# A change to a kernel

A Trainium2 kernel in raw Bass. Each change is traced through the code before it is run; then its result is given, and at the end why.

## The inputs

From the reference program:

~~~python
D_MODEL = 1024
BATCH = 1
SEQ = 512
DEPTH = 1
MLA_HEADS = 8
MLA_NOPE = 64
MLA_ROPE = 32
MLA_V = 64
MLA_Q_LORA = 512
MLA_KV_LORA = 256
DIL_HEADS = 8
DIL_HEAD_DIM = 64
DIL_PATTERNS = ((128, 1), (512, 4), (2048, 16))
DIL_WIDTH = DIL_HEADS * DIL_HEAD_DIM
MIX_WIDTH = MLA_HEADS * MLA_V + DIL_WIDTH
IN_COLS = MLA_Q_LORA + MLA_KV_LORA + MLA_ROPE + 3 * DIL_WIDTH
SPLITS = (MLA_Q_LORA,
          MLA_Q_LORA + MLA_KV_LORA,
          MLA_Q_LORA + MLA_KV_LORA + MLA_ROPE,
          MLA_Q_LORA + MLA_KV_LORA + MLA_ROPE + DIL_WIDTH,
          MLA_Q_LORA + MLA_KV_LORA + MLA_ROPE + 2 * DIL_WIDTH)
D_FF = 2816
CONV_WIDTH = 3
ROPE_THETA = 10000.0
EPS = 1e-6
Q_BLOCK = 128
NEG_INF = -1e30
N_META = 16
SSM_WIDTH = 1024
SSM_GROUP = 16
SSM_GROUPS = SSM_WIDTH // SSM_GROUP
SSM_STATE = 64
DT_MIN = 1e-3
DT_MAX = 1e-1
HGRN_WIDTH = 1024
HGRN_HEAD_DIM = 128
HGRN_HEADS = HGRN_WIDTH // HGRN_HEAD_DIM
HGRN_CHUNK = 16
_drawn_inputs = setup_inputs
def setup_inputs(seed=0):
    out = dict(first_inputs(seed))
    for name, value in second_inputs(seed + 1).items():
        if name != "x":
            out[name + "_2"] = value
    return out
def setup_inputs(seed=0):
    import zlib
    import numpy as np
    out = dict(_drawn_inputs(seed))
    spreads = {}
    factors = {'g_mix_norm': 8.0,
     'g_q_lat': 8.0,
     'g_kv_lat': 8.0,
     'g_mla_q_nope': 8.0,
     'g_mla_q_pe': 8.0,
     'g_mla_k_nope': 8.0,
     'g_mla_k_pe': 8.0,
     'g_dil_q': 8.0,
     'g_dil_k': 8.0,
     'g_ffn_norm': 2.914,
     'b_conv': 7.138,
     'mix_norm_g_2': 3.794,
     'ssm_lambda_re_2': 64.0,
     'ssm_lambda_im_2': 26.2,
     'ssm_log_dt_2': 27.784,
     'ssm_b_re_2': 36.216,
     'ssm_b_im_2': 36.768,
     'ssm_c_re_2': 37.024,
     'ssm_c_im_2': 36.824,
     'hgrn_norm_g_2': 26.353,
     'ffn_norm_g_2': 12.32,
     'conv_b_2': 25.539,
     'final_norm_g_2': 8.117}
    for name, (base, spread) in spreads.items():
        noise = np.random.default_rng([zlib.crc32(name.encode()), seed]).standard_normal(out[name].shape)
        drawn = base * np.exp(spread * noise) if base else spread * noise
        out[name] = __import__('jax').numpy.asarray(drawn.astype(out[name].dtype))
    for name, factor in factors.items():
        out[name] = (out[name] * factor).astype(out[name].dtype)
    return out
~~~

## The kernel

This version passes the check below. Parts that the changes do not touch are left out, as marked.

~~~python
from contextlib import ExitStack
import numpy as np
import concourse.bass as bass
from concourse import mybir
ALU = mybir.AluOpType
ACT = mybir.ActivationFunctionType
F32 = mybir.dt.float32
F32R = mybir.dt.float32r
I32 = mybir.dt.int32
P = 128
D = 1024
KD = D // P
# ... lines 13 to 19 left out
TB2 = -(-T2 // P)
# ... lines 21 to 25 left out
CK = 16
NCK = T2 // CK
NB32 = NCK // 2
NB64 = NCK // 4
HEADS = 8
HD = 64
RD = 32
QL, KVL = 512, 256
# ... lines 34 to 57 left out
def host_constants():
# ... lines 59 to 74 left out
    def count(delta):
        d = P * delta + qi - ki
# ... lines 77 to 83 left out
    misc = np.zeros((P, P))
    misc[:, 0], misc[:, 1] = inv64, inv32
    misc[:, 4:6] = p[:, None] // 64 == np.arange(2)[None]
    misc[:, 6:8] = p[:, None] // 32 == 2 * np.arange(2)[None]
    misc[:, 64:] = p[:, None] // 16 == 2 * (p[None, :64] // 16)
    return np.concatenate([ident, ones, misc, b64, b32, rot(64), rot(32)] + mla + dil + [chunk],
                          axis=1).astype(np.float32)
CONST = {n: i * P for i, n in enumerate(["ident", "ones", "misc", "b64", "b32", "r64", "r32", "mla", "_m1",
                                         "_m2", "_m3", "dil", "_d1", "_d2", "_d3", "chunk"])}
NCONST = len(CONST) * P
# ... lines 94 to 103 left out
class Plan:
    def __init__(self):
        self.load_of, self.free, self.full = [], [], []
# ... lines 107 to 109 left out
    def gemm(self, name, n, dmas=1):
        self.unit0[name], self.job0[name] = len(self.free), len(self.full)
        for i in range(n):
# ... lines 113 to 115 left out
            self.full.append(self.mark)
    def shared(self, name, units, jobs, dmas=1):
        self.unit0[name], self.job0[name] = len(self.free), len(self.full)
        self.full += [self.mark + 1 + j for j in range(jobs)]
# ... lines 120 to 123 left out
    def ahead(self, job):
        if job == 0:
            return []
        lo, hi = self.full[job - 2] if job > 1 else 0, self.full[job - 1]
# ... lines 128 to 136 left out
def make_plan():
# ... lines 138 to 155 left out
    p.shared("i0", 2, TB2)
    p.shared("i1", 2, TB2)
    p.gemm("ga", 8)
    p.shared("i2", 2, TB2)
    p.shared("i3", 2, TB2)
# ... lines 161 to 172 left out
def emit(nc, A, out):
    plan = make_plan()
    plan.close()
    ctx = ExitStack()
    with ctx:
        def sem(name):
            return ctx.enter_context(nc.semaphore(name))
        base = -(-nc.sbuf_base // 64) * 64
        end = nc.sbuf_usable_end
        def at(name, shape, off, dt=F32):
            n = 4 * int(np.prod(shape[1:]))
            assert base + off + n <= end, (name, base + off + n - end)
            return nc.alloc_sbuf_tensor_at(name, shape, dt, offset=base + off)
        cst = at("cst", [P, NCONST], 0)
# ... lines 187 to 205 left out
        SQO = o
        sq = at("sq", [P, 2, T2], o)
        o += 8 * T2
        RSO = o
# ... lines 210 to 216 left out
        qodd = at("qodd", [P, HEADS // 2, T1], ZREG)
        kodd = at("kodd", [P, HEADS // 2, T1], ZREG + 16384)
        o += 8 * KD * T2
        FREE = o
# ... lines 221 to 251 left out
        row = 4 * T2
# ... lines 253 to 256 left out
        uD = [at(f"uD{i}", [P, LC, NC5], MC + row * i) for i in range(4)]
        WC = [at(f"WC{i}", [P, BP, 2, (LC + 1) * SH], MC + 4608 * i) for i in range(2)]
        TT = [at("TT0", [P, 2 * BP, P], MC + 9216), at("TT1", [P, 2 * BP, P], SQO)]
        tw = at("tw", [P, BP, (LC + 1) * SH], MC + 13312)
        MD = FREE + 50688
# ... lines 262 to 280 left out
        braw = at("braw", [P, 2, PAIRS, SH], ZUO + 4096)
        s5row = at("s5row", [PAIRS, 3, P], ZUO + 8192)
        drow = at("drow", [SG, SH], ZUO + 9728)
        dtrow = at("dtrow", [PAIRS, 2], ZUO + 9792)
        u_dram = nc.dram_tensor("u_scratch", (KD, P, LC, NC5), F32, kind="Internal").ap()
        y_dram = nc.dram_tensor("y_scratch", (KD, P, LC, NC5), F32, kind="Internal").ap()
# ... lines 287 to 293 stand in the diff
        yalo = at("yalo", [P, KD, T2], FREE, F32R)
        QH = at("QH", [P, KD, T2], FREE + R8)
        yblo = at("yblo", [P, KD, T2], FREE + R8, F32R)
        KH = at("KH", [P, KD, T2], FREE + 2 * R8)
        ybhi = at("ybhi", [P, KD, T2], FREE + 2 * R8, F32R)
        Vt = at("Vt", [P, TB2, D], MD)
        yahi = at("yahi", [P, KD, T2], MD, F32R)
        ME = MD + 20480
        LF = at("LF", [P, KD, T2], ME)
        Sg = [at(f"Sg{i}", [P, NB64, P], ME + 8192 * i) for i in range(2)]
        mrg = at("mrg", [P, KD, T2], ME)
        ko = at("ko", [P, 4, P], ME + R8)
        sT = [at(f"sT{i}", [P, TB2, P], ME + R8 + 2048 + 2560 * i) for i in range(2)]
        ogt = [at(f"ogt{i}", [P, T2], ME + R8 + row * i) for i in range(4)]
        dec = at("dec", [P, KD, NCK], SQO)
        dec2 = at("dec2", [P, KD, NB32], SQO + 4 * KD * NCK)
        dpair = at("dpair", [P, KD, NB64, 2], SQO + 4 * KD * (NCK + NB32))
        dquad = at("dquad", [P, KD, NB64, 4], 4 * CONST["mla"] + row)
        kout = at("kout", [P, T2], RSO)
        gat = [at(f"gat{i}", [P, T2], ZUO + row * i) for i in range(2)]
        gtile = [at(f"gtile{i}", [P, T2], b) for i, b in enumerate((SQO, SQO + row, RSO))]
# ... lines 315 to 317 left out
        ps = ctx.enter_context(nc.psum_tensor("ps", [P, 8, 512], F32))
        def const(name, rows=P, n=P):
            return cst[0:rows, CONST[name]:CONST[name] + n]
        def col(name, k=0, rows=slice(0, P)):
# ... lines 322 to 331 left out
        def late_pair(ap):
            return ap.rearrange("p (c r t) -> p c r t", r=2, t=2 * CK)[:, :, 1, :]
        def second(ap):
            return ap.rearrange("p (c r t) -> p c r t", r=2, t=CK)[:, :, 1, :]
# ... lines 336 to 347 left out
        marks = sem("marks")
# ... lines 349 to 366 left out
                                                             sem("ghi_done"), sem("glo_done"))
        pads = sem("pads")
        s5_in, s5_turn, s5_vec, s5_bb = sem("s5_in"), sem("s5_turn"), sem("s5_vec"), sem("s5_bb")
        dt_wide = sem("dt_wide")
        s5_exp, s5_sin = sem("s5_exp"), sem("s5_sin")
# ... lines 372 to 378 stand in the diff
        scan_t, scan_u, scan_done, tt_zero = sem("scan_t"), sem("scan_u"), sem("scan_done"), sem("tt_zero")
        wc_done, k_mm, k_out, k_done, y_mm, y_done = (sem("wc_done"), sem("k_mm"), sem("k_out"), sem("k_done"),
                                                      sem("y_mm"), sem("y_done"))
        tt_in = [sem("tt_in0"), sem("tt_in1")]
        yT_in, gelu_done, yhi_done, ylo_done, ya_done = (sem("yT_in"), sem("gelu_done"), sem("yhi_done"),
                                                         sem("ylo_done"), sem("ya_done"))
        lb_in, lb_sig, lb_done = sem("lb_in"), sem("lb_sig"), sem("lb_done")
        lf_done, cum_done, ep_done, em_done, kin_done, dec_done = (
            sem("lf_done"), sem("cum_done"), sem("ep_done"), sem("em_done"), sem("kin_done"), sem("dec_done"))
        q32_done = sem("q32_done")
        rmask_done, xe_re, wc_re = sem("rmask_done"), sem("xe_re"), sem("wc_re")
        kout_done, kt_mm, ko_done = sem("kout_done"), sem("kt_mm"), sem("ko_done")
        gsc_mm, sT_done, dl_mm, st_done, o_mm, o_done = (sem("gsc_mm"), sem("sT_done"), sem("dl_mm"), sem("st_done"),
# ... lines 392 to 417 left out
        def wait_job_out(eng, n, i=None, step=4):
            eng.wait_ge(emptied[n % 2], plus(n // 2 + 1, i, step // 2))
# ... lines 420 to 449 left out
        def half(n, h):
            w = (T1 if n in (3, 6) else T3 if n == 5 else T2) // 2
            t0 = h * w + (SKIP if n == 5 else 0)
            return slice(t0, t0 + w)
        def job_half(n, h):
            return slice(0, HT2 - META) if n == 4 and h == 0 else slice(HT2 - META, T1) if n == 4 else half(n, h)
# ... lines 456 to 476 left out
        for name, n, t0, g, i0 in (("ql", 4, 14, -2, 0), ("kvl", 2, 12, -1, 0), ("dq", 4, 0, 0, 0), ("dk", 4, 4, 1, 0),
                                   ("qp", 2, 16, 2, 0), ("kpe", 1, 18, 2, 2), ("kn", 4, 12, 3, 0), ("qn01", 2, 8, 4, 0),
                                   ("qn23", 2, 10, 4, 2)):
            for j in range(n):
                RAW[plan.job0[name] + j] = (t0 + j, g, i0 + j)
# ... lines 482 to 484 left out
        J, U = plan.job0, plan.unit0
        SCAN_STEPS = NC5 - 2
        TS2 = [0, P, 2 * P, 3 * P, T2 - P]
        STEPS = [(kind, hp, i) for kind in ("dil", "mla") for hp in range(HEADS // 2) for i in range(QB)]
# ... lines 489 to 493 left out
        SUM_STEPS = [t for t in range(HEADS // 2 * QB, NS) if t % QB >= 2]
# ... lines 495 to 515 left out
        def unit_views(name, j):
            def whole(src, k=KD, c=P):
                return [(lambda s: s[:, 0:k * c].rearrange("p (k c) -> p k c", k=k), src)]
            if name in ("ql", "kvl"):
                c0 = (0 if name == "ql" else QL) + j * P
                return whole(w_in[:, :, c0:c0 + P])
# ... lines 522 to 524 left out
            if name in ("dq", "dk"):
                c0 = QL + KVL + RD + (0 if name == "dq" else 512) + j * P
                return whole(w_in[:, :, c0:c0 + P])
            if name == "dv":
                c0 = QL + KVL + RD + 1024
                return whole(w_in[:, 2 * j:2 * j + 2, c0:c0 + 512], 2, 512)
# ... lines 531 to 555 left out
        def ada_load(eng, a):
            if a in (16, 17):
                eng.wait_ge(mod_mm, 4)
            elif a in (24, 25):
# ... lines 560 to 563 left out
            elif a >= 16 + RING and a not in (34, 35):
# ... lines 565 to 568 left out
        def stage_free(eng, n, i=None, step=4):
            if n < NST:
                return
            eng.wait_ge(split_done, plus(plan.loads[n - NST][1] + 1, i, step))
# ... lines 573 to 583 left out
        def stream_rest(eng, n0, count, view):
# ... lines 585 to 587 left out
            with eng.Fori(0, count // 4 - 1) as i:
                for j in range(4):
                    n = n0 + j
                    eng.wait_ge(split_done, i * 4 + (plan.loads[n + 4 - NST][1] + 1))
# ... lines 592 to 595 left out
        def ffn_loads(eng, f):
            up, down = kpn(A[f["up"]][0]), kpn(A[f["down"]][0])
            for kind, c, n in FFN_ORDER:
                n0 = plan.w_load[U[f["key"] + kind + str(c)]]
                if f["g2"] is None and (kind, c) == ("down", 2):
                    eng.wait_ge(marks, plan.full[J[f["key"] + "up2"] + 11])
                    eng.dma_start(gfin[:, :], A["final_norm_g_2"].rearrange("(a d) -> a d", a=1).to_broadcast([P, D]))\
# ... lines 603 to 612 left out
        def _(sp):
            sp.dma_start(cst[:, 0:3 * P], A["consts"][:, 0:3 * P]).then_inc(s_cst, 16)
            for t in range(QB):
                sp.dma_start(xrow[:, t, :], A["x"][0, t * P:(t + 1) * P, :]).then_inc(s_xin, 16)
            def ada_block(u):
                r, half, kind = u // 4, u // 2 % 2, u % 2
                c0 = D * (1 - kind) + 256 * r
                if u >= 8:
                    sp.wait_ge(bulk_in[u % 8], 16)
                sp.dma_start(adab[:, u, :, :], w_ada[:, 4 * half:4 * half + 4, c0:c0 + 256]).then_inc(bulk_in[u % 8], 16)
# ... lines 623 to 634 left out
            sp.dma_start(cst[:, 3 * P:], A["consts"][:, 3 * P:]).then_inc(s_cst2, 16)
# ... lines 636 to 646 left out
            sp.wait_ge(marks, plan.full[J["dv"] + QB - 1])
# ... lines 648 to 654 left out
            for tiles in (HT[rope, 12:16, :], kodd[rope, :, :]):
                sp.dma_start(tiles, HT[0:RD, 18:19, :].to_broadcast([RD, 4, T1])).then_inc(rows_in, 16)
# ... lines 657 to 667 left out
            def weights(name, j):
                c0 = {"u": 0, "q": 1024, "f": 2048, "og": 4096, "ga": 5120, "gb": 6144}
# ... lines 670 to 739 left out
        def _(act):
            link = Chain(act, a_link)
            def split_hi(u, i=None, step=4):
                slot, value = plan.landed[plan.w_load[u]]
                act.wait_ge(landed[slot], plus(value, i, 16 * step // NST))
                if u >= NHL:
                    act.wait_ge(marks, plus(plan.free[u - NHL], i, step))
# ... lines 747 to 840 left out
            def raw(name, j, split=True):
# ... lines 842 to 845 left out
                act.wait_ge(marks, plan.full[job])
# ... lines 847 to 916 left out
            def value_out(name, j, V, split=True):
# ... lines 918 to 921 left out
                act.wait_ge(marks, plan.full[n])
# ... lines 923 to 992 left out
            def up_job(f, c, job0, pair0, i, j):
                T, job = f["T"], job0 + j
                act.wait_ge(marks, plus(plan.full[job], i, 4))
# ... lines 996 to 1001 left out
                if j % 2:
# ... lines 1003 to 1006 left out
                    if c == 2:
                        act.wait_ge(marks, plan.full[J[f["key"] + "down0"] + 7])
                    elif f["key"] != "b1":
                        act.wait_ge(marks, plan.full[J["b1down2"] + 7])
# ... lines 1011 to 1030 left out
            def u_job(j):
                n = J["u"] + j
                act.wait_ge(marks, plan.full[n])
# ... lines 1034 to 1041 left out
            def spilled(name, j, fn):
                n, m = J[name] + j, spill_no(name, j)
                act.wait_ge(marks, plan.full[n])
# ... lines 1045 to 1050 left out
            def value_job(c, j):
                n = J["i%d" % c] + j
                act.wait_ge(marks, plan.full[n])
                act.activation(Vt[:, j, c * 256:(c + 1) * 256], ps[:, 2 * (n % 2), 0:256], ACT.Copy)\
# ... lines 1055 to 1078 left out
            for c in range(2):
                for j in range(TB2):
# ... lines 1081 to 1092 left out
            def gate_log(h):
                act.wait_ge(hgate_in[h // 2], 16)
                act.activation(LF[:, h, :], KH[:, h, :], ACT.Ln, scale=gsc[:, 3, h:h + 1],
                               bias=gsc[:, 2, h:h + 1]).then_inc(lf_done, 1)
            def gate_exps(h):
                act.wait_ge(cum_done, h + 1)
                if h >= 2:
                    act.wait_ge(dec_done, h - 1)
# ... lines 1101 to 1104 left out
            for j in range(TB2):
# ... lines 1106 to 1110 left out
            for j in range(TB2):
                ahead("i3", j)
                gate_exps(j)
                value_job(3, j)
            for h in range(TB2, HEADS):
# ... lines 1116 to 1120 left out
            def heads_out(h):
                act.wait_ge(o_mm, h + 1)
                act.activation(QH[:, h, 0:256], ps[:, 4, 0:256], ACT.Copy)
                act.activation(QH[:, h, 256:T2], ps[:, 5, 0:272], ACT.Copy).then_inc(o_done, 1)
                act.wait_ge(o_done, h + 1)
                act.activation(KH[:, h, :], QH[:, h, :], ACT.Square).then_inc(osq_done, 1)
            act.wait_ge(yT_in, 16 * KD)
# ... lines 1128 to 1134 stand in the diff
                if h:
                    heads_out(h - 1)
                if 1 <= h <= 4:
                    for k in (2 * h - 2, 2 * h - 1):
                        act.activation(y5[:, k, :], y5[:, k, :], ACT.Gelu_apprx_tanh).then_inc(gelu_done, 1)
            act.wait_ge(marks, plan.full[J["gb"] + 7])
# ... lines 1141 to 1143 left out
            heads_out(HEADS - 1)
# ... lines 1145 to 1149 left out
            act.wait_ge(o_mm, HEADS)
            for j in range(8):
                ahead("glu", j)
                if j % 2:
                    for h in (j - 1, j):
                        act.wait_ge(ostat_mm, h + 1)
                        act.activation(wide(KH[:, h, :], T2), ps[:, 4 + 2 * (h % 2):6 + 2 * (h % 2), 0:HT2], ACT.Ln,
                                       scale=1.0 / P, bias=small[:, 0:1]).then_inc(oln_done, 1)
                n = J["glu"] + j
                act.wait_ge(marks, plan.full[n])
# ... lines 1160 to 1165 left out
            act.wait_ge(oln_done, HEADS)
            for j in range(8):
                ahead("sp", j)
                if j == 0:
                    for h in range(HEADS):
                        act.activation(KH[:, h, :], KH[:, h, :], ACT.Exp, scale=-0.5).then_inc(ors_done, 1)
                if 2 <= j < 6:
                    for h in (2 * j - 4, 2 * j - 3):
                        act.wait_ge(og_done, h + 1)
                        act.activation(ybhi[:, h, :], QH[:, h, :], ACT.Copy).then_inc(ybhi_done, 1)
            act.wait_ge(marks, plan.full[J["glu"] + 7])
# ... lines 1177 to 1203 left out
        def _(pe):
# ... lines 1205 to 1217 left out
            def gemm(name, j, x_hi, x_lo, T, ks=KD, i=None, fresh=None):
# ... lines 1219 to 1224 left out
                products(n, T, ks, lambda a, k: a[u % NHL][:, k * P:(k + 1) * P], x_hi, x_lo, fresh)\
                    .then_inc(marks, 1)
# ... lines 1227 to 1238 left out
            def scaled_turn(k):
                if k == 2:
                    pe.wait_ge(dve_setup, 3)
                elif k > 2:
# ... lines 1243 to 1262 left out
            def last_job(n, x_hi, x_lo, ks, between=None, behind=None):
# ... lines 1264 to 1267 left out
                for h in range(2):
# ... lines 1269 to 1276 left out
                    mm.then_inc(marks if h else half_mm, 1)
# ... lines 1278 to 1302 left out
            def first_pair(n, name):
# ... lines 1304 to 1308 left out
                for h in range(2):
                    c = half(n, h)
                    for k in range(KD):
                        pe.wait_ge(zlo_done, nbase[n] + KD * h + k + 1)
                        for j in range(2):
# ... lines 1314 to 1318 left out
                            if (h, k) == (1, KD - 1):
                                mm.then_inc(marks, 1)
# ... lines 1321 to 1330 left out
            def first_products(k, jobs):
                pe.wait_ge(zlo_done, k + 1)
                for j in jobs:
# ... lines 1334 to 1338 left out
                    if k == KD - 1:
                        mm.then_inc(marks, 1)
# ... lines 1341 to 1376 left out
            def tokens_out(name, units, jobs, xh, xl, ks, kw, starts=TS2, at={}):
                for j in range(jobs):
# ... lines 1379 to 1388 left out
                    mm.then_inc(marks, 1)
# ... lines 1390 to 1416 left out
            def several(name, j, ks, x):
# ... lines 1418 to 1420 left out
                products(n, T1, ks, lambda a, k: a[u % NHL][:, (ks * j + k) * P:(ks * j + k + 1) * P], *x)\
                    .then_inc(marks, 1)
# ... lines 1423 to 1461 left out
            def scores(q):
# ... lines 1463 to 1465 left out
                t, c = slice(i * P, (i + 1) * P), slice(0, (i + 1) * P)
                if q == NS // 2:
                    pe.wait_ge(rows_in, 128)
                for r in range(2):
                    if kind == "dil":
                        rows = slice(HD * r, HD * r + HD)
                        qh, kh = HT[rows, hp, t], HT[rows, 4 + hp, c]
                    elif r == 0:
# ... lines 1474 to 1631 left out
            def kernels(b):
# ... lines 1633 to 1638 left out
                for q in range(BP):
                    for c in range(2):
                        for g in range(2):
                            r = slice(SP * g, SP * g + SP)
# ... lines 1643 to 1645 left out
            def outputs(b):
# ... lines 1647 to 1650 left out
                for q in range(BP):
# ... lines 1652 to 1654 left out
                    for c in range(2):
                        for g in range(2):
                            r = slice(SP * g, SP * g + SP)
# ... lines 1658 to 1660 left out
            def value_jobs(c):
                name = "i%d" % c
                for j in range(TB2):
# ... lines 1664 to 1673 left out
                    mm.then_inc(marks, 1)
# ... lines 1675 to 1684 left out
                if b + 2 < NB5:
                    kernels(b + 2)
            value_jobs(2)
            value_jobs(3)
            def head_scores(h):
                pe.wait_ge(kin_done, h + 1)
                if h == 0:
                    pe.wait_ge(y_done, NB5)
                if h >= 2:
                    pe.wait_ge(o_done, h - 1)
                for b, t0 in enumerate(TS2):
                    w, q0 = (P, t0) if b < 4 else (CK, T2 - CK)
                    mm = pe.matmul(ps[:, 4 if b < 4 else 5, (b % 4) * P:(b % 4) * P + w], KH[:, h, t0:t0 + P],
                                   QH[:, h, q0:q0 + w], start=True, stop=True)
                mm.then_inc(gsc_mm, 1)
# ... lines 1700 to 1706 stand in the diff
            def head_second(h):
# ... lines 1708 to 1733 stand in the diff
                pe.wait_ge(st_done, NB64 * (h + 1))
                if h:
                    pe.wait_ge(o_done, h)
                def o_cols(t0, w):
                    return ps[:, 4, t0:t0 + w] if t0 < 256 else ps[:, 5, t0 - 256:t0 - 256 + w]
                for b in range(TB2):
                    w, q0 = (P, TS2[b]) if b < 4 else (CK, T2 - CK)
                    pe.matmul(o_cols(q0, w), Vt[:, b, h * P:(h + 1) * P], sT[h % 2][:, b, 0:w], start=True, stop=False,
                              skip_group_check=True)
                    for c in range(max(q0 // (4 * CK), 1), -(-(q0 + w) // (4 * CK))):
                        n = min(4 * CK, T2 - 4 * CK * c)
                        mm = pe.matmul(o_cols(4 * CK * c, n), Sg[h % 2][:, c - 1, :], QH[:, h, 4 * CK * c:4 * CK * c + n],
# ... lines 1746 to 1751 left out
            for h in range(HEADS):
                head_scores(h)
                if h:
                    head_keys(h)
                gate_job(2 * h)
                if h == 0:
# ... lines 1758 to 1770 stand in the diff
                if j % 2 == 0:
                    for h in (j, j + 1):
                        pe.wait_ge(osq_done, h + 1)
                        if h == 0:
                            pe.wait_ge(o_done, HEADS)
                        if h == 1:
                            pe.wait_ge(st_done, NB64 * HEADS)
                        if h >= 2:
                            pe.wait_ge(oln_done, h - 1)
                        for b, t0, t1 in halves(T2):
                            mm = pe.matmul(ps[:, 4 + 2 * (h % 2) + b, 0:HT2], const("ones"), KH[:, h, t0:t1],
# ... lines 1782 to 1792 left out
        def _(dve):
            link = Chain(dve, v_link)
            def split_lo(u, i=None, step=4):
                dve.wait_ge(hi_done, plus(u + 1, i, step))
                dve.tensor_tensor(wlo[u % NHL][:], stage[plan.w_load[u] % NST][:], whi[u % NHL][:].bitcast(F32),
                                  ALU.subtract).then_inc(split_done, 1)
            def residual_last(n, gate):
                job = J[RES[n]] + 7
                for h in range(2):
                    if h == 0:
                        dve.wait_ge(half_mm, n - 2)
                    else:
                        dve.wait_ge(marks, plan.full[job])
# ... lines 1806 to 1838 left out
            misc = cst[:, CONST["misc"]:CONST["misc"] + P]
            def table(w):
                a, r, t = tab[:, 2 * w, :], angt[:, 0, :], angt[:, 1, :]
                link(dve.tensor_scalar(r, posf[:, :], misc[:, w:w + 1], None, ALU.mult))
# ... lines 1843 to 1850 left out
            def column(r, k):
# ... lines 1852 to 1860 left out
                elif k < KD - 1:
# ... lines 1862 to 1864 left out
            def columns(r, k0, k1):
                for k in range(k0, k1):
# ... lines 1867 to 1951 left out
            def ahead(name, j):
                for u in plan.ahead(J[name] + j):
# ... lines 1954 to 2079 left out
            def residual(job, T, gate, m, i, base):
                dve.wait_ge(marks, plus(plan.full[job], i, 4))
# ... lines 2082 to 2103 left out
            def ffn(b):
# ... lines 2105 to 2107 left out
                for kind, c, n in FFN_ORDER:
# ... lines 2109 to 2134 left out
                    if b == 0 and (kind, c) == ("up", 2):
                        dve.wait_ge(s5_in, 16 * 22)
                        dve.tensor_copy(s5row[:, 2, :].rearrange("q (r p) -> q r p", r=2),
                                        dtrow[:, :].unsqueeze(2).to_broadcast([PAIRS, 2, SP])).then_inc(dt_wide, 1)
# ... lines 2139 to 2147 left out
            def rows_out(j):
                dve.wait_ge(ot_mm, j + 1)
                dve.tensor_tensor(orow[:, :, j * P:(j + 1) * P], ps[:, 6 + j % 2, :].rearrange("p (t d) -> p t d", d=P),
                                  gfin[:, j * P:(j + 1) * P].unsqueeze(1).to_broadcast([P, QB, P]), ALU.mult)\
# ... lines 2152 to 2185 left out
            def over_h(v):
                return v.unsqueeze(2).to_broadcast([P, PAIRS, SH])
# ... lines 2188 to 2197 left out
            def double(n):
                by = [Pw[:, c, n:n + 1, :].to_broadcast([P, n, PAIRS]) for c in range(2)]
# ... lines 2200 to 2203 left out
            def ssm_params(step):
# ... lines 2205 to 2215 left out
                elif step == 1:
# ... lines 2217 to 2227 left out
                elif step == 3:
# ... lines 2229 to 2245 left out
                elif step == 4:
# ... lines 2247 to 2250 left out
                elif step == 5:
                    product_im(BB[:, 1, :, :], *bb)
                elif step == 6:
# ... lines 2254 to 2259 left out
                elif step == 7:
# ... lines 2261 to 2263 left out
                elif step == 8:
# ... lines 2265 to 2270 left out
                elif step in (9, 11, 13):
                    xe_real(step // 2 - 4)
            def xe_real(b):
                q = slice(BP * b, BP * b + BP)
# ... lines 2275 to 2279 left out
                pw = [Pr[:, c, :, q].rearrange("p j q -> p q j").unsqueeze(3).to_broadcast(shape) for c in range(2)]
                bb = [BB[:, c, q, :].unsqueeze(2).to_broadcast(shape) for c in range(2)]
# ... lines 2282 to 2292 left out
            def wc_real(b):
                q = slice(BP * b, BP * b + BP)
# ... lines 2295 to 2302 left out
                pw = [Pw[:, c, :, q].rearrange("p j q -> p q j").unsqueeze(3).to_broadcast(shape) for c in range(2)]
                cc = [CC[:, c, q, :].unsqueeze(2).to_broadcast(shape) for c in range(2)]
# ... lines 2305 to 2308 left out
            def skip(b):
                shape = [SH, 2 * BP, SH]
                link(dve.tensor_tensor(dtmp[:, :, :], const("ident", SH, SH).unsqueeze(1).to_broadcast(shape),
                                       Dg[:, 8 * b:8 * b + 8].unsqueeze(2).to_broadcast(shape), ALU.mult))
# ... lines 2313 to 2316 left out
            def scan(j0, j1):
                for j in range(j0, min(j1, SCAN_STEPS)):
                    if j:
                        dve.wait_ge(scan_done, j)
                    dve.tensor_tensor(sc5[:, :, :, :], AA[:, :, :, :],
                                      S5[:, :, :, j + 1:j + 2].rearrange("p q c a -> p q (a c)").unsqueeze(2)
                                      .to_broadcast([P, PAIRS, 2, 2]), ALU.mult).then_inc(scan_t, 1)
# ... lines 2324 to 2351 left out
            for c in range(2):
                for j in range(TB2):
                    ahead("i%d" % c, j)
                    scan(52 + 2 * (TB2 * c + j), 54 + 2 * (TB2 * c + j))
# ... lines 2356 to 2363 left out
            def into_gates(h):
                dve.wait_ge(ep_done, h + 1)
                dve.wait_ge(qgate_in[h // 2], 16)
                link(dve.tensor_tensor(QH[:, h, :], QH[:, h, :], ex[h % 2][:, :], ALU.mult))
                link(dve.tensor_copy(dec[:, h, :], ex[h % 2][:, :].rearrange("p (c t) -> p c t", t=CK)[:, :, CK - 1]))
                pairs = dec[:, h, 0:NCK - 1].rearrange("p (c r) -> p c r", r=2)
                dve.tensor_tensor(dec2[:, h, :], pairs[:, :, 0], pairs[:, :, 1], ALU.mult).then_inc(dec_done, 1)
                dve.wait_ge(em_done, h + 1)
                dve.wait_ge(cum_done, h + 1)
                dve.tensor_tensor(KH[:, h, :], KH[:, h, :], LF[:, h, :], ALU.mult).then_inc(kin_done, 1)
            dve.wait_ge(rmask_done, 1)
            for j in range(TB2):
                ahead("i2", j)
            for h in range(HEADS):
                dve.wait_ge(lf_done, h + 1)
                link(dve.tensor_tensor_scan(LF[:, h, :], rmask[:, :], LF[:, h, :], 0.0, ALU.mult, ALU.add))
                dve.tensor_scalar(KH[:, h, :], KH[:, h, :], gsc[:, 0, h:h + 1], gsc[:, 3, h:h + 1], ALU.mult, ALU.add)\
                   .then_inc(cum_done, 1)
            for j in range(TB2):
                ahead("i3", j)
            for h in range(HEADS):
                into_gates(h)
            dve.wait_ge(kin_done, HEADS)
            dve.wait_ge(dec_done, HEADS)
# ... lines 2388 to 2393 left out
            dve.tensor_tensor(dquad[:, :, :, 0], d2[:, :, :, 0], d2[:, :, :, 1], ALU.mult)
            dve.tensor_tensor(dquad[:, :, :, 1], d[:, :, :, 1], dquad[:, :, :, 2], ALU.mult).then_inc(dec_done, 1)
            def gate_job(m):
                name, j = ("og", m) if m < 8 else ("gb", m - 8)
                ahead(name, j)
            def states(h, c0, c1):
# ... lines 2400 to 2407 stand in the diff
                        dve.wait_ge(st_done, n)
                        dve.scalar_tensor_tensor(out=Sg[h % 2][:, c, :], in0=Sg[h % 2][:, c - 1, :],
                                                 scalar=dquad[:, h, c, 0:1], in1=delta, op0=ALU.mult, op1=ALU.add)\
                           .then_inc(st_done, 1)
            for h in range(HEADS):
# ... lines 2413 to 2417 left out
                dve.copy_predicated(s[:, 4, 0:CK], mask[:, P - CK:P].bitcast(I32), ps[:, 5, 0:CK])
                dve.copy_predicated(s[:, 0:4, :], mask.bitcast(I32).unsqueeze(1).to_broadcast([P, 4, P]),
                                    ps[:, 4, :].rearrange("p (b t) -> p b t", b=4)).then_inc(sT_done, 1)
                gate_job(2 * h)
                dve.wait_ge(gsc_mm, 3 * h + 2)
                dve.wait_ge(sT_done, 3 * h + 1)
                mask = cst[:, CONST["misc"] + 64:CONST["misc"] + P].bitcast(I32).rearrange("p (k t) -> p k t", t=CK)
                dve.copy_predicated(s[:, 0:4, :].rearrange("p b (k r t) -> p b k r t", r=2, t=CK)[:, :, :, 1, :],
                                    mask.unsqueeze(1).to_broadcast([P, 4, 4, CK]),
                                    ps[:, 5, 256:512].rearrange("p (b k t) -> p b k t", b=4, t=CK)).then_inc(sT_done, 1)
                dve.wait_ge(gsc_mm, 3 * h + 3)
                dve.wait_ge(sT_done, 3 * h + 2)
                c0 = CONST["misc"] + 6
                for k in range(2):
                    ins = dve.copy_predicated(
                        s[:, 0:4, :].rearrange("p b (k r t) -> p b k r t", r=2, t=2 * CK)[:, :, k, 1, :],
                        cst[:, c0 + k:c0 + k + 1].bitcast(I32).unsqueeze(1).to_broadcast([P, 4, 2 * CK]),
                        ps[:, 4, 0:256].rearrange("p (b k t) -> p b k t", b=4, t=2 * CK)[:, :, k, :])
                ins.then_inc(sT_done, 1)
# ... lines 2437 to 2455 left out
            for j in range(8):
                ahead("sp", j)
                if 1 <= j < 5:
                    for h in (2 * j - 2, 2 * j - 1):
                        dve.wait_ge(ors_done, h + 1)
                        dve.scalar_tensor_tensor(out=QH[:, h, :], in0=QH[:, h, :], scalar=col("hg"), in1=KH[:, h, :],
                                                 op0=ALU.mult, op1=ALU.mult).then_inc(on_done, 1)
                    for h in (2 * j - 2, 2 * j - 1):
                        dve.wait_ge(on_done, h + 1)
                        dve.wait_ge(hgate_in[h % 4], 16 * (h // 4 + 2))
                        dve.tensor_tensor(QH[:, h, :], QH[:, h, :], ogt[h % 4][:, :], ALU.mult).then_inc(og_done, 1)
                if 3 <= j < 7:
                    for h in (2 * j - 6, 2 * j - 5):
                        dve.wait_ge(ybhi_done, h + 1)
                        dve.tensor_tensor(yblo[:, h, :], QH[:, h, :], ybhi[:, h, :].bitcast(F32), ALU.subtract)\
                           .then_inc(yblo_done, 1)
                n = J["sp"] + j
                dve.wait_ge(marks, plan.full[n])
# ... lines 2474 to 2479 left out
            for j in range(8):
                ahead("hp", j)
                n, m = J["hp"] + j, KD + j
                dve.wait_ge(marks, plan.full[n])
# ... lines 2484 to 2503 left out
            for h in range(2):
                dve.wait_ge(ot_mm, KD + h)
                r = slice(7 * P, 8 * P)
                dve.tensor_tensor(orow[:, 2 * h:2 * h + 2, r], ps[:, 7 - h, 0:2 * P].rearrange("p (t d) -> p t d", d=P),
                                  gfin[:, r].unsqueeze(1).to_broadcast([P, 2, P]), ALU.mult).then_inc(ot_done, 1)
# ... lines 2509 to 2515 left out
        def _(pool):
            pool.dma_start(posi[:, :], A["positions"][0:1, :].to_broadcast([P, SEQ])).then_inc(s_pos, 16)
# ... lines 2518 to 2524 left out
            def cosines(g, p):
# ... lines 2526 to 2528 left out
                pool.tensor_tensor(HT[:, t0:t0 + n, :], HT[:, t0:t0 + n, :],
                                   tab[:, w:w + 1, :].to_broadcast([P, n, T1]), ALU.mult).then_inc(gcos_done, 1)
# ... lines 2531 to 2562 left out
            for c, n in enumerate(("ssm_b_re_2", "ssm_b_im_2")):
                pool.wait_ge(marks, plan.full[next(up_jobs)])
                pool.dma_start(braw[:, c, :, :], A[n][0].rearrange("(q r) p h -> (r p) q h", r=2)).then_inc(s5_in, 16)
            for c, n in enumerate(("ssm_c_re_2", "ssm_c_im_2")):
                v = A[n][0].rearrange("(o q r) h p -> o r q h p", q=8, r=2)
                for o in range(4):
                    for r in range(2):
                        pool.wait_ge(marks, plan.full[next(up_jobs)])
                        pool.dma_start(crow[:, c, o, r * SP:(r + 1) * SP], v[o, r]).then_inc(s5_in, 16)
            pool.wait_ge(marks, plan.full[next(up_jobs)])
            pool.dma_start(drow[:, :], A["ssm_d_2"][0].rearrange("(g h) -> g h", h=SH)).then_inc(s5_in, 16)
            plink(pool.memset(rmask[:, :], 1.0))
            plink(pool.memset(rmask[:, :].rearrange("p (c t) -> p c t", t=CK)[:, :, 0], 0.0))
            pool.wait_ge(s5_bb, 1)
            for b in range(NB5):
                q = slice(BP * b, BP * b + BP)
# ... lines 2579 to 2585 left out
                pw = [Pr[:, c, :, q].rearrange("p j q -> p q j").unsqueeze(3).to_broadcast(shape) for c in range(2)]
                bb = [BB[:, c, q, :].unsqueeze(2).to_broadcast(shape) for c in range(2)]
# ... lines 2588 to 2598 left out
            for b in range(NB5):
                q = slice(BP * b, BP * b + BP)
# ... lines 2601 to 2605 left out
                pw = [Pw[:, c, :, q].rearrange("p j q -> p q j").unsqueeze(3).to_broadcast(shape) for c in range(2)]
                cc = [CC[:, c, q, :].unsqueeze(2).to_broadcast(shape) for c in range(2)]
# ... lines 2608 to 2612 left out
            for name, tiles, done in (("f", KH, hgate_in), ("q", QH, qgate_in)):
# ... lines 2614 to 2620 left out
            pool.memset(kout[:, 0:T1], 0.0).then_inc(rmask_done, 1)
            def keys_out(h):
                pool.wait_ge(kin_done, h + 1)
                pool.wait_ge(dec_done, HEADS + 1)
# ... lines 2625 to 2629 left out
                chunks = KH[:, h, 0:T1].rearrange("p (q c t) -> p q c t", c=4, t=CK)
                pool.tensor_tensor(kout4[:, :].rearrange("p (q c t) -> p q c t", c=4, t=CK), chunks,
                                   dquad[:, h, :, :].unsqueeze(3).to_broadcast([P, NB64, 4, CK]), ALU.mult)\
                    .then_inc(kout_done, 1)
                pool.tensor_tensor(kout[:, 0:T1].rearrange("p (q c t) -> p q c t", c=4, t=CK)[:, :, 0:2, :], chunks[:, :, 0:2, :],
                                   dpair[:, h, :, :].unsqueeze(3).to_broadcast([P, NB64, 2, CK]), ALU.mult)\
                    .then_inc(kout_done, 1)
            def query_second(h):
                pool.wait_ge(gsc_mm, 3 * h + 1)
                q2 = second(QH[:, h, 0:(NCK - 1) * CK])
                pairs = dec[:, h, 0:NCK - 1].rearrange("p (c r) -> p c r", r=2)
                pool.tensor_tensor(q2, q2, pairs[:, :, 0].unsqueeze(2).to_broadcast([P, NB32, CK]), ALU.mult)\
                    .then_inc(q32_done, 1)
            def query_third(h):
                pool.wait_ge(gsc_mm, 3 * h + 3)
                q3 = late_pair(QH[:, h, 0:T1])
# ... lines 2646 to 2673 stand in the diff
                    pool.wait_ge(og_done, h - 3)
                pool.dma_start(ogt[h % 4][:, :], z_dram["og"][h]).then_inc(hgate_in[h % 4], 16)
            def gate_load(m):
                name, j = ("ga", m) if m < 8 else ("gb", m - 8)
                wait_spilled(pool, name, j)
                if 3 <= m < 8 + 3:
                    wait_job_out(pool, J["sp"] + m - 3)
                elif m >= 8 + 3:
                    pool.wait_ge(mrg_done, m - 8 - 2)
                pool.dma_start(gtile[m % 3][:, :], z_dram[name][j]).then_inc(qgate_in[m % 3], 16)
            pool.wait_ge(o_mm, HEADS)
# ... lines 2685 to 2711 left out
~~~

## The check

Each version is built for the chip and then run in the instruction-level simulator with its race detector on. The run must end, and the outputs must be finite and agree with the reference within bounds. A version can fail by a data race, a semaphore race, a deadlock, NaN or inf, wrong values, a read of memory that it has not written, or a refusal by the build. The simulator fills memory that was never written with NaN and refuses most reads of bytes that still belong to an earlier tile.

## Change 1, to the kernel above

~~~diff
--- before.py
+++ after.py
@@ -287,7 +287,6 @@
         z_dram = {n: nc.dram_tensor(n + "_scratch", (KD, P, T2), F32, kind="Internal").ap() for n in SPILLED}
         spill = [at(f"spill{i}", [P, T2], ZUO + row * i) for i in range(2)]
         ex = [at("ex0", [P, T2], ZUO + 2 * row), at("ex1", [P, T2], SQO + row)]
-        vm = [at(f"vm{i}", [P, 2, P], SQO + row + 1024 * i) for i in range(2)]
         kout4 = at("kout4", [P, T1], ZUO + 2 * row)
         rmask = at("rmask", [P, T2], 4 * CONST["mla"])
         y5 = at("y5", [P, KD, T2], FREE)
@@ -372,7 +371,6 @@
         us_out = bulk_in[0:4]
         spill_out = bulk_in[4:6]
         hgate_in, qgate_in = [sem(f"hgate_in{i}") for i in range(4)], [sem(f"qgate_in{i}") for i in range(4)]
-        vm_done = sem("vm_done")
         u5_in = bulk_in[6:8]
         ys_out = sem("ys_out")
         xe_done, xe_t, we_done, e_mm, e_done = sem("xe_done"), sem("xe_t"), sem("we_done"), sem("e_mm"), sem("e_done")
@@ -1128,7 +1126,7 @@
             for h in range(HEADS):
                 act.wait_ge(kt_mm, h + 1)
                 if h:
-                    act.wait_ge(dl_mm, 4 * h)
+                    act.wait_ge(dl_mm, h)
                 act.activation(ko[:, :, :].rearrange("p b d -> p (b d)"), ps[:, 6, :], ACT.Copy).then_inc(ko_done, 1)
                 gate_job(2 * h)
                 gate_job(2 * h + 1)
@@ -1700,7 +1698,7 @@
             def head_keys(h):
                 pe.wait_ge(kout_done, 2 * h + 1)
                 if h:
-                    pe.wait_ge(st_done, NB64 * (h - 1) + 6)
+                    pe.wait_ge(st_done, NB64 * (h - 1) + 7)
                 for b in range(4):
                     mm = pe.transpose(ps[:, 6, b * P:(b + 1) * P], kout4[:, b * P:(b + 1) * P], const("ident"))
                 mm.then_inc(kt_mm, 1)
@@ -1708,26 +1706,32 @@
                 pe.wait_ge(sT_done, 3 * h + 1)
                 pe.wait_ge(q32_done, 2 * h + 1)
                 for b in range(4):
-                    mm = pe.matmul(ps[:, 5, 256 + 64 * b:320 + 64 * b].rearrange("p (k t) -> p k t", t=CK),
-                                   KH[:, h, b * P:(b + 1) * P], second(QH[:, h, b * P:(b + 1) * P]),
-                                   start=True, stop=True)
+                    for m in range(2):
+                        k0 = b * P + 64 * m
+                        mm = pe.matmul(ps[64 * m:64 * m + 64, 5, 256 + 64 * b:320 + 64 * b].rearrange("p (k t) -> p k t", t=CK),
+                                       KH[:, h, k0:k0 + 64], second(QH[:, h, b * P:(b + 1) * P]), start=True, stop=True)
                 mm.then_inc(gsc_mm, 1)
             def head_third(h):
                 pe.wait_ge(kout_done, 2 * h + 2)
                 for b in range(4):
-                    mm = pe.matmul(ps[:, 4, 64 * b:64 * b + 64].rearrange("p (k t) -> p k t", t=2 * CK),
-                                   kout[:, b * P:(b + 1) * P], late_pair(QH[:, h, b * P:(b + 1) * P]),
-                                   start=True, stop=True)
+                    for m in range(2):
+                        k0 = b * P + 64 * m
+                        mm = pe.matmul(ps[64 * m:64 * m + 64, 4, 64 * b:64 * b + 64].rearrange("p (k t) -> p k t", t=2 * CK),
+                                       kout[:, k0:k0 + 64], late_pair(QH[:, h, b * P:(b + 1) * P]), start=True, stop=True)
                 mm.then_inc(gsc_mm, 1)
-            def head_deltas(h, b):
-                if b == 0:
-                    pe.wait_ge(ko_done, h + 1)
-                elif NB64 * h + 2 * b > 2:
-                    pe.wait_ge(st_done, NB64 * h + 2 * b - 2)
-                n = 4 * h + b
-                pe.wait_ge(vm_done, n + 1)
-                pe.matmul(ps[:, 6 + b % 2, 0:2 * P], ko[:, b, :], vm[n % 2][:, :, :].rearrange("p c v -> p (c v)"),
-                          start=True, stop=True).then_inc(dl_mm, 1)
+            def head_deltas(h):
+                pe.wait_ge(ko_done, h + 1)
+                if h:
+                    pe.wait_ge(st_done, NB64 * h)
+                else:
+                    wait_job_out(pe, J["i3"] + TB2 - 2)
+                    wait_job_out(pe, J["i3"] + TB2 - 1)
+                for b in range(4):
+                    for g in range(2):
+                        r = slice(4 * CK * g, 4 * CK * g + 4 * CK)
+                        mm = pe.matmul(ps[:, 6 + g, b * P:(b + 1) * P], ko[r, b, :], Vt[r, b, h * P:(h + 1) * P],
+                                       start=True, stop=True)
+                mm.then_inc(dl_mm, 1)
             def head_values(h):
                 pe.wait_ge(sT_done, 3 * min(h + 2, HEADS))
                 pe.wait_ge(q32_done, 2 * h + 2)
@@ -1758,13 +1762,10 @@
                     head_keys(h)
                 head_second(h)
                 head_third(h)
-                head_deltas(h, 0)
-                head_deltas(h, 1)
+                head_deltas(h)
                 gate_job(2 * h + 1)
                 if h:
                     head_values(h - 1)
-                head_deltas(h, 2)
-                head_deltas(h, 3)
             head_values(HEADS - 1)
             for j in range(8):
                 gemm("glu", j, zx(zhi), zx(zlo), T2, fresh=(ylo_done, 0) if j == 0 else None)
@@ -2400,8 +2401,8 @@
                 for c in range(c0, c1):
                     n = NB64 * h + c
                     if c % 2 == 0:
-                        dve.wait_ge(dl_mm, 4 * h + c // 2 + 1)
-                    delta = ps[:, 6 + c // 2 % 2, (c % 2) * P:(c % 2 + 1) * P]
+                        dve.wait_ge(dl_mm, h + 1)
+                    delta = ps[:, 6 + c % 2, (c // 2) * P:(c // 2 + 1) * P]
                     if c == 0:
                         dve.tensor_copy(Sg[h % 2][:, c, :], delta).then_inc(st_done, 1)
                     else:
@@ -2646,28 +2647,12 @@
                 pairs = dec2[:, h, :].rearrange("p (c r) -> p c r", r=2)
                 pool.tensor_tensor(q3, q3, pairs[:, :, 0].unsqueeze(2).to_broadcast([P, NB64, 2 * CK]), ALU.mult)\
                     .then_inc(q32_done, 1)
-            def value_rows(h, b):
-                n = 4 * h + b
-                if n >= 2:
-                    pool.wait_ge(dl_mm, n - 1)
-                else:
-                    pool.wait_ge(dec_done, HEADS)
-                    pool.wait_ge(marks, plan.full[J["i3"] + TB2 - 1])
-                    wait_job_out(pool, J["i3"] + TB2 - 2)
-                    wait_job_out(pool, J["i3"] + TB2 - 1)
-                c0 = CONST["misc"] + 4
-                pool.tensor_tensor(vm[n % 2][:, :, :], Vt[:, b, h * P:(h + 1) * P].unsqueeze(1).to_broadcast([P, 2, P]),
-                                   cst[:, c0:c0 + 2].unsqueeze(2).to_broadcast([P, 2, P]), ALU.mult).then_inc(vm_done, 1)
             keys_out(0)
             for h in range(HEADS):
                 query_second(h)
-                value_rows(h, 0)
-                value_rows(h, 1)
                 query_third(h)
                 if h + 1 < HEADS:
                     keys_out(h + 1)
-                value_rows(h, 2)
-                value_rows(h, 3)
             def og_load(h):
                 wait_spilled(pool, "og", h)
                 if h >= 4:
~~~

### Trace

1. The hunks in order.
- Drops `vm` (SBUF at `SQO + row`) and the semaphore `vm_done`.
- ScalarE `ko` copy waits `dl_mm >= h` instead of `4 * h`.
- `head_keys` waits `st_done >= NB64*(h-1) + 7` instead of `+ 6`.
- `head_second`, `head_third`: each matmul becomes two, output partitions `64*m:64*m+64`, banks 5 and 4, stationary 64 columns wide.
- `head_deltas(h)`: eight K=64 matmuls, rows `r` of `ko` and `Vt`, output `ps[:, 6 + g, b*P:(b+1)*P]`, one `dl_mm` increment.
- PE loop calls it once, before `head_values(h - 1)`.
- `states` waits `dl_mm >= h + 1`, reads `ps[:, 6 + c % 2, (c // 2) * P:...]`.
- GpSimd `value_rows` goes, with its waits.

2. Sizes. `256:T2` is copied from `0:272`, so T2 = 528, NCK = 33, NB64 = 8, TB2 = 5. `st_done` rises by 8 per head, matching `st_done >= NB64 * HEADS`.

3. Values of the deltas. Before: `vm[:, c, :]` was V times the mask `p // 64 == c`, so chunk `2b + c` summed over tokens `64c:64c+64` of block b. Now g = 0 gives `r = 0:64`, g = 1 gives `64:128`: the same sums. Chunk `2b + g` lands in bank `6 + g`, columns `128b`. The reader: c = 0 bank 6 col 0; c = 1 bank 7 col 0; c = 5 bank 7 col 256 (b = 2, g = 1); c = 7 bank 7 col 384. Writer and reader agree. Each matmul has `start=True, stop=True` and none accumulates, so cleared bits cost nothing.

4. Legality of the delta matmuls. `ko[r, b, :]` and `Vt[r, b, ...]` both start at partition 0 or both at 64; output is 128 partitions by 128 fp32 columns, within one bank. Is there a row-tile collision? The Trainium skill, "PSUM — Partial Sum Buffer", says different row tiles may not write one bank at once. Row tile 0 writes only bank 6, row tile 64 only bank 7. Neighbours: the preceding `head_third` writes bank 4; the bank 6 transposes finished before, since `pe.wait_ge(ko_done, h + 1)` follows `kt_mm`. The banks of `gate_job` on PE are in lines left out.

5. Split score matmuls. `KH[:, h, k0:k0+64]` with `k0 = 128b + 64m` gives 64 output partitions, placed at `64m`: for b = 3, m = 1, keys 448:512 go to partitions 64:128, columns 448:512 of bank 5. Together the halves cover what one matmul covered. The Trainium skill, "TensorE: Matmul & The Clock Gate", has the output's start partition select the column tile at 0/32/64/96, and has matmuls complete in program order. So 64 is legal, and `mm.then_inc(gsc_mm, 1)` on the last one covers all eight. The halves occupy different quadrants. `gsc_mm` still rises three times per head.

6. `dl_mm` counts. One increment per head, total 8. ScalarE at h overwrites `ko` after `dl_mm >= h`: h = 1 needs 1, h = 7 needs 7, meaning all reads of `ko` by head h-1 are done. VectorE needs `h + 1` at c = 0, 2, 4, 6. Increments come from PE alone, each behind waits on consumers of the one before. The third user, `value_rows`, is deleted.

7. Bank 6 against the next transposes. `head_keys(h)` writes all of bank 6. VectorE's last bank 6 read of head h-1 is c = 6, whose increment brings `st_done` to `8(h-1) + 7`. For h = 1 that is 7, for h = 7 it is 55: exactly the new wait. The c = 7 read is in bank 7 and can run beside the transposes and the ScalarE copy from bank 6 without sharing a bank. That copy follows `kt_mm`, so it also follows c = 6.

8. Banks 6 and 7 against the deltas. Bank 6: ScalarE's read ends at `ko_done >= h + 1`. Bank 7: `st_done >= NB64 * h` covers c = 7 of head h-1 (8 for h = 1, 56 for h = 7). All eight writes precede `dl_mm`, so no VectorE read overlaps them. Earlier users of bank 7 before head 0 are left out; the old `head_deltas(0, 1)` wrote bank 7 columns 0:256 with no `st_done` wait, the new one writes 0:512 at the same point, after `y_done >= NB5` in `head_scores(0)`. After the loop, the statistics matmul for h = 1 into banks 6 and 7 waits `st_done >= 64`.

9. Deadlock in the PE order. Trip h: scores, `head_keys(h)`, second, third, deltas(h), `head_values(h-1)`. Demand now: all of `states(h-1)` before deltas(h), as the old `head_deltas(h, 1)` already had it, and, new, through c = 6 before `head_keys(h)`, which is ahead of `head_second(h)`. Can VectorE get there? `states(h-1, ...)` needs only `dl_mm >= h`, issued in trip h-1, earlier than before for c = 4..7. The placing of the `states` calls (lines 2413-2417, 2437-2455) is left out. From printed lines: the old wait `+ 6` required c = 5 before `head_second(h)`, so c = 5 precedes `dve.wait_ge(gsc_mm, 3*h + 2)` in VectorE's order. Whether c = 6 shares that call is not printed. For c = 7, every printed VectorE wait in trip h (`gsc_mm` up to `3h + 3`) is met before deltas(h). The printed lines show no cycle.

10. `Sg` reuse. `states(h)` writes `Sg[h % 2]`, read by `head_values(h-2)`, issued in trip h-1. It is gated by `dl_mm >= h + 1` from deltas(h), later in matmul order. Old code had c = 0..3 in the same position; c = 4..7 now start before `head_values(h-1)`, which reads the other buffer. `head_values(h)` still waits `st_done >= NB64*(h+1)`.

11. Waits lost with `value_rows`: `dec_done >= HEADS` (guarded `vm` over `ex[1]`, moot now), `marks` for the last `i3` job, two `wait_job_out`, and `dl_mm`. PE now reads `Vt` blocks 0..3 directly; ScalarE writes them in `value_job`. The two `wait_job_out` calls move to PE at h = 0, one per parity of `emptied`, naming jobs 3 and 4 of `i3`, the last writers. Later heads inherit them by queue order. `head_values` reads `Vt` after that point too.

12. GpSimd without those waits. `query_third(h)` writes `late_pair(QH)` after `gsc_mm >= 3h + 3`, its own wait, covering the PE reads of `head_scores`, `head_second` and `head_third`; `head_second` waited on `q32_done`, so `query_second`'s write is ordered too. `keys_out(h+1)` overwrites `kout4` and `kout`: it follows the `gsc_mm >= 3h + 3` wait, reached after `head_third(h)` and the transposes of head h; lines 2625-2629 are left out. After the loop, `gtile[1]` and `ogt` alias bytes guarded by `o_mm >= HEADS` or unseen waits; `vm` only removes a user there.

13. Weighing. Values, counts and bank guards match at first, middle and last trips. The riskiest new access is the bank 6 transpose against VectorE's c = 6 read, closed by `pe.wait_ge(st_done, NB64 * (h - 1) + 7)`; next is the delta write into bank 7, closed by `st_done >= NB64 * h`. The residual doubt is a deadlock from the unseen placing of `states`. The forecast is a pass.

Verdict before the run: it passes the check (chance of passing: 80 in 100).

### Result

The version failed with a data race.

~~~text
PsumBankConflict: PSUM bank conflict (core 0): PE WRITE(ps) and the earlier DVE READ(ps) both use PSUM bank 4, partitions 0-31, and nothing orders them: the earlier instruction is DVE instruction #1179 and engine PE is only synchronized with DVE instructions through #1174.
Prior Instruction I-16376 : DVE CopyPredicated out=[dt.float32@sT0_172_set+96:[[640, 128], [128, 4], [1, 32]]] in=[dt.int32@cst_49_set+263:[[2048, 128], [0, 4], [0, 32]], dt.float32@ps_set+2080:[[4096, 128], [64, 4], [1, 32]]]  update:S[sT_done]++1
Current Instruction I-9317 :  PE Matmult wait:S[kin_done]>=2 out=[dt.float32@ps_set+2048:[[4096, 128], [1, 128]]] in=[dt.float32@QH_161_set+528:[[4224, 128], [1, 128]], dt.float32@KH_163_set+528:[[4224, 128], [1, 128]]] start_tensor_calc=True stop_tensor_calc=True tile_size=(128, 128) tile_position=(0, 0) 
~~~

## Why change 1 failed

Another version passed the same check. Against the failing version:

~~~diff
--- before.py
+++ after.py
@@ -1688,6 +1688,8 @@
                 pe.wait_ge(kin_done, h + 1)
                 if h == 0:
                     pe.wait_ge(y_done, NB5)
+                if h == 1:
+                    pe.wait_ge(sT_done, 3)
                 if h >= 2:
                     pe.wait_ge(o_done, h - 1)
                 for b, t0 in enumerate(TS2):
~~~

The message pairs VectorE's last `copy_predicated` of head 0 (`sT0`, `ps_set+2080`: bank 4, column 32, so k = 1; it raises `sT_done` to 3) with the first matmul of `head_scores(1)` (`QH_161_set+528`, output `ps_set+2048`, columns 0:128). The read covers columns 32:64 and 96:128 of that range. `head_scores(1)` waits only `kin_done >= 2`.

These lines also stand in the earlier kernel. There `head_deltas(0, 2)` and `head_deltas(0, 3)` closed trip 0 with `st_done >= 2` and `>= 4`. `states(0, ...)` must follow that copy in VectorE's order: the printed block from the first copy to the third contains no `states` call, and a call before it would wait on `dl_mm`, which needs `sT_done >= 1`. The new `head_deltas(0)` waits on no `st_done`. For h >= 2, `head_values(h - 2)` waits `sT_done >= 3 * h` earlier on PE; trip 0 has no `head_values`.

The rule, in the message and in the Trainium skill, "PSUM — Partial Sum Buffer": two engines on one bank × quadrant need ordering. The added `pe.wait_ge(sT_done, 3)` for h == 1 waits on that very copy, a real cure that also covers the bank 5 read. By that page a chip overlap gives a collision error and wrong reads; not run on a chip.

The trace in hindsight. No step checked the readers of banks 4 and 5 against the next head's writes. Step 11 lists only "Waits lost with `value_rows`"; it missed the waits lost with the calls `head_deltas(h, 2)` and `head_deltas(h, 3)`. Step 8 examined `st_done` only as a guard for banks 6 and 7, and noted only that the old `head_deltas(0, 1)` had no `st_done` wait, without asking what the old waits of `head_deltas(0, 2)` and `head_deltas(0, 3)` ordered. Step 5 checked bank 4's writers for shape and count only. The assumption was that unchanged `head_scores` kept its protection.

The printed code showed the gap: `head_scores` has guards for `h == 0` and `h >= 2` and none for h = 1, and `if h: head_values(h - 1)` skips trip 0. Step 13's "bank guards match at first, middle and last trips" is false for bank 4 at h = 1. The other counts hold on recount. The deadlock doubt of step 9 did not arise in the passing version.

To carry over. When calls are merged or moved in an engine's loop, list every wait that leaves the end of the trip and check which unchanged PSUM writes of the next trip relied on it. Run the second trip by hand, where guards such as `h == 0` and `h >= 2` both skip.
